# A change to a kernel

A Trainium2 kernel in raw Bass. Each change is traced through the code before it is run; then its result is given, and at the end why.

## The inputs

From the reference program:

~~~python
D_MODEL = 1024
BATCH = 1
SEQ = 1024
DEPTH = 1
DEC_BATCH = 8
DEC_SEQ = 1
PAST_LEN = 2048
PAGE_SIZE = 128
HEAD_DIM = 64
RET_WIDTH = D_MODEL // 2
RET_HEADS = RET_WIDTH // HEAD_DIM
NSA_WIDTH = D_MODEL - RET_WIDTH
NSA_HEADS = NSA_WIDTH // HEAD_DIM
NSA_KV_HEADS = 2
NSA_GROUP = NSA_HEADS // NSA_KV_HEADS
KV_WIDTH = NSA_KV_HEADS * HEAD_DIM
MIX_WIDTH = RET_WIDTH + NSA_WIDTH
N_BRANCH = 3
IN_SPLITS = (RET_WIDTH, RET_WIDTH, RET_WIDTH, RET_WIDTH, NSA_WIDTH,
             KV_WIDTH, KV_WIDTH, KV_WIDTH, KV_WIDTH, KV_WIDTH, KV_WIDTH,
             NSA_HEADS * N_BRANCH)
IN_WIDTH = 4 * RET_WIDTH + NSA_WIDTH + 6 * KV_WIDTH + NSA_HEADS * N_BRANCH
D_FF = 4 * D_MODEL
CMP_BLOCK = 64
CMP_HIDDEN = HEAD_DIM
N_SELECT = 16
WINDOW = 512
Q_BLOCK = 128
RET_CHUNK = 128
ROPE_BASE = 10000.0
EPS = 1e-6
NEG = -1e30
SCALE = HEAD_DIM ** -0.5
kernel_name = 'hymba_retnet_nsa_step'
~~~

The reference program's inputs, by name, type and shape:

~~~text
x_prompt: float32 [1, 1024, 1024]
x_sample: float32 [8, 1, 1024]
state_ret: float32 [1, 8, 8, 64, 64]
cache_cmp_k: float32 [1, 160, 128, 2, 64]
cache_cmp_v: float32 [1, 160, 128, 2, 64]
cache_sel_k: float32 [1, 160, 128, 2, 64]
cache_sel_v: float32 [1, 160, 128, 2, 64]
cache_win_k: float32 [1, 8, 512, 2, 64]
cache_win_v: float32 [1, 8, 512, 2, 64]
page_table: int32 [8, 16]
ln_pre_mix: float32 [1, 1024]
w_in: float32 [1, 1024, 3352]
ret_gn_w: float32 [1, 512]
cmp_pos_k: float32 [1, 64, 64]
cmp_w1_k: float32 [1, 64, 64, 64]
cmp_w2_k: float32 [1, 64, 64]
cmp_pos_v: float32 [1, 64, 64]
cmp_w1_v: float32 [1, 64, 64, 64]
cmp_w2_v: float32 [1, 64, 64]
w_o: float32 [1, 1024, 1024]
ln_post_mix: float32 [1, 1024]
ln_pre_ffn: float32 [1, 1024]
w_up: float32 [1, 1024, 4096]
w_down: float32 [1, 4096, 1024]
ln_post_ffn: float32 [1, 1024]
~~~

## The kernel

This version passes the check below. Parts that the changes do not touch are left out, as marked.

~~~python
import math
from contextlib import ExitStack
import numpy as np
import concourse.bass as bass
from concourse import mybir
ALU = mybir.AluOpType
ACT = mybir.ActivationFunctionType
AX = mybir.AxisListType
F32 = mybir.dt.float32
F32R = mybir.dt.float32r
BF16 = mybir.dt.bfloat16
I32 = mybir.dt.int32
P = 128
D_MODEL, SEQ, DEC = 1024, 1024, 8
HD = 64
RH, NH, G, R = 8, 8, 2, 4
PAST, PAGE, WIN = 2048, 128, 512
# ... lines 18 to 23 left out
TOK = SEQ + DEC
TN = TOK // 3
KT = D_MODEL // P
NB = SEQ // P
# ... lines 28 to 31 left out
ROWS = DEC * NH
CP = 40
_COLS = [("ident", P), ("perm", P), ("headmean", P), ("ones", P), ("causal", P), ("winlow", P),
         ("cos", TOK), ("sin", TOK), ("inner", RH * P), ("qdec", 4 * P), ("kdec", RH), ("cdec", 4),
         ("gamma", 4), ("cmpbias", NB * CP), ("cmpvalid", NB * CP),
# ... lines 37 to 46 left out
def constants():
# ... lines 48 to 63 left out
    pos = np.concatenate([np.arange(SEQ), np.full(DEC, PAST)]).astype(np.float32)
# ... lines 65 to 77 left out
    place = np.arange(CP)
    block = np.where(place % 32 < NB, 2 * (place % 32) + place // 32, SEQ)
# ... lines 80 to 83 left out
    own = row[:, None] // R == np.arange(DEC * G)[None, :]
# ... lines 85 to 89 left out
    put("headrows", row[:, None] // R == row[None, :] // R)
# ... lines 91 to 115 left out
class Memory:
    def __init__(self, nc):
# ... lines 118 to 154 left out
        self.kcpT = self.place("cmp_kT_prompt", [P, G, CP], F32, lo + 2048)
        self.vcs = self.place("cmp_v_decoded", [P, 4, P], F32, lo + 2400 - 32)
        self.vcp = self.place("cmp_v_prompt", [CP, P], F32, lo + 4416)
# ... lines 158 to 172 left out
    def __init__(self, ctx, m, ps, x_hi=None, x_lo=None):
        self.m, self.ps = m, ps
# ... lines 175 to 214 left out
def stage_prepare(nc, m, ps, io):
    with Stage(nc, "prep") as ctx:
# ... lines 217 to 230 left out
        def span(h):
            return (slice(0, 512), slice(512, 1024), slice(SEQ, TOK))[h]
# ... lines 233 to 250 left out
        def _(act):
            act.wait_ge(xs_loaded, 16)
            act.activation(junk[0:DEC, :], xs[:], ACT.Square, accum_out=sums[0:DEC, NB:NB + 1]).then_inc(squares, 1)
            for t in range(NB):
# ... lines 255 to 257 left out
                act.activation(junk[:], x[:, t, :], ACT.Square, accum_out=sums[:, t:t + 1]).then_inc(squares, 1)
# ... lines 259 to 309 left out
def stage_project(nc, m, ps, io):
    with Stage(nc, "proj") as ctx:
# ... lines 312 to 320 left out
        qd = m.place("ret_q_decayed", [P, SEQ], F32, o)
# ... lines 322 to 367 left out
        def _(pe):
            w.start(pe)
            pe.sem_inc(out_copied, 3)
            with pe.Fori(0, 4) as j:
# ... lines 372 to 386 left out
                pe.transpose(ps[0:DEC, 3, 0:P], kT[:, SEQ:TOK], m.c("ident"))
                pe.transpose(ps[0:DEC, 3, P:2 * P], vT[:, SEQ:TOK], m.c("ident")).then_inc(turned, 1)
# ... lines 389 to 401 left out
                def scores(i):
                    if i >= 2:
                        pe.wait_ge(scores_masked, j * 8 + (i - 1))
                    for h in range(2):
                        rows = slice(h * HD, (h + 1) * HD)
                        last = pe.matmul(ps[:, 3 - 2 * (i % 2) + h, 0:P], kT[rows, i * P:(i + 1) * P],
                                         qT[rows, i * P:(i + 1) * P], start=True, stop=True)
                    last.then_inc(scores_made, 1)
                pe.wait_ge(dec_state, j * 2 + 2)
                pe.wait_ge(w.bank_free, j * 12 + (3 + 12))
                scores(0)
                for b in range(DEC):
                    for h in range(2):
                        rows = slice(h * HD, (h + 1) * HD)
                        last = pe.matmul(ps[rows, 5, b:b + 1], s_new[rows, b, :], qT[rows, SEQ + b:SEQ + b + 1],
# ... lines 417 to 420 left out
                for i in range(NB):
                    if i + 1 < NB:
                        scores(i + 1)
# ... lines 424 to 436 left out
            for c in range(7):
# ... lines 438 to 443 left out
                pe.transpose(ps[0:DEC, 5, 0:P], tmpF[:, SEQ:TOK], m.c("ident")).then_inc(feat_turned, 1)
        @block.scalar
        def _(act):
# ... lines 447 to 450 left out
            with act.Fori(0, 4) as j:
# ... lines 452 to 469 left out
                for n, (cols, src) in enumerate(((slice(SEQ, TOK), ps[:, 5, 0:DEC]), (slice(0, 512), ps[:, 6, :]),
                                                 (slice(512, SEQ), ps[:, 7, :]))):
# ... lines 472 to 486 left out
        def _(dve):
# ... lines 488 to 491 left out
            with dve.Fori(0, 4) as j:
# ... lines 493 to 509 left out
                dve.tensor_tensor(qd[:].rearrange("p (b n) -> p b n", n=P), qT[:, 0:SEQ].rearrange("p (b n) -> p b n", n=P),
# ... lines 511 to 596 left out
def stage_decode(nc, m, ps, io):
    with Stage(nc, "dec") as ctx:
# ... lines 599 to 609 left out
        A = m.A
# ... lines 611 to 630 left out
        col = m.place("dec_columns", [ROWS, 16], F32, o + 2976)
# ... lines 632 to 713 left out
        def _(act):
            for n in range(5 * DEC):
# ... lines 716 to 719 left out
                if n == 3:
                    act.wait_ge(cmp_dve, 3)
                    act.activation(pc[:], pc[:], ACT.Exp, bias=col[:, 1:2], accum_out=col[:, 2:3]).then_inc(cmp_exp, 1)
# ... lines 723 to 725 left out
            act.activation(p[:, 0:PAST + 1], p[:, 0:PAST + 1], ACT.Exp, bias=col[:, 6:7], accum_out=col[:, 8:9]).then_inc(soft_exp, 1)
            act.wait_ge(soft_dve, 8)
            act.activation(p[:, PAST + 1:], p[:, PAST + 1:], ACT.Exp, bias=col[:, 7:8], accum_out=col[:, 9:10]).then_inc(soft_exp, 1)
# ... lines 729 to 734 left out
        def _(dve):
            dve.memset(qz[:], 0.0).then_inc(cleared, 1)
            for h in range(NH):
                src = m.nqT[(h % 2) * HD:(h % 2 + 1) * HD, h // 2, SEQ:TOK]
                dve.tensor_copy(qc[:, :, h], src).then_inc(q_ready, 1)
            dve.wait_ge(cleared, 1)
            for h in range(NH):
                g = h // R
                src = m.nqT[(h % 2) * HD:(h % 2 + 1) * HD, h // 2, SEQ:TOK]
                flat = qz[g * HD:(g + 1) * HD].rearrange("p b r -> p (b r)")
                dve.tensor_copy(flat[:, h:h + (ROWS + NH) * (DEC - 1) + 1:ROWS + NH], src).then_inc(q_ready, 1)
            for w, kd in enumerate((m.selkT, m.winkT)):
                for g in range(G):
                    dve.tensor_copy(knew[g * HD:(g + 1) * HD, w, :], kd[g * HD:(g + 1) * HD, g, SEQ:TOK]).then_inc(q_ready, 1)
# ... lines 749 to 754 left out
            step.done(dve.tensor_reduce(col[:, 0:1], pc[:], AX.X, ALU.max))
            step.fence(dve)
            step.done(dve.tensor_scalar(col[:, 1:2], col[:, 0:1], -1.0, None, ALU.mult))
            dve.wait_ge(cmp_exp, 1)
            dve.reciprocal(col[:, 3:4], col[:, 2:3]).then_inc(soft_dve, 1)
            dve.wait_ge(soft_dve, 1)
            step.done(dve.tensor_scalar(pc[:], pc[:], col[:, 3:4], None, ALU.mult))
# ... lines 762 to 764 left out
            step.done(dve.tensor_reduce(imp[:, 0, :].rearrange("p (h q) -> p h q", h=2),
                                        halves[:].rearrange("p (h b q g) -> p h q b g", h=2, b=4, g=G), AX.XY, ALU.add))
# ... lines 767 to 778 left out
            step.done(dve.tensor_reduce(imp[:, 2, :], gt[:], AX.X, ALU.add))
# ... lines 780 to 794 left out
            soft.done(dve.tensor_reduce(col[:, 4:5], p[:, 0:PAST + 1], AX.X, ALU.max))
            soft.fence(dve)
            soft.done(dve.tensor_scalar(col[:, 6:7], col[:, 4:5], -1.0, None, ALU.mult))
            soft.done(dve.tensor_reduce(col[:, 5:6], p[:, PAST + 1:], AX.X, ALU.max))
            soft.fence(dve)
            soft.done(dve.tensor_scalar(col[:, 7:8], col[:, 5:6], -1.0, None, ALU.mult))
            soft.done(dve.tensor_scalar(pc[:], pc[:], gates[:, 0:1], None, ALU.mult))
            for w, cols in enumerate((slice(0, PAST + 1), slice(PAST + 1, PAST + WIN + 2))):
                dve.wait_ge(soft_exp, w + 1)
                soft.done(dve.reciprocal(col[:, 10 + w:11 + w], col[:, 8 + w:9 + w]))
                soft.fence(dve)
                soft.done(dve.tensor_scalar(p[:, cols], p[:, cols], col[:, 10 + w:11 + w], gates[:, 1 + w:2 + w], ALU.mult, ALU.mult))
# ... lines 807 to 809 left out
            for h in range(NH):
                g = h // R
                dve.tensor_copy(m.mixT[(h % 2) * HD:(h % 2 + 1) * HD, 4 + h // 2, SEQ:TOK],
                                ps[g * HD:(g + 1) * HD, 4, h:ROWS:NH]).then_inc(placed, 1)
def stage_compress(nc, m, ps, io):
    with Stage(nc, "comp") as ctx:
# ... lines 816 to 831 left out
        A = m.A
# ... lines 833 to 840 left out
        bias = m.small[:, 32:34]
# ... lines 842 to 933 left out
        def _(act):
# ... lines 935 to 943 left out
            for n, (kv, r) in enumerate(rounds):
# ... lines 945 to 949 left out
                act.activation(xh[:, 0:w], ps[:, 4 + n % 2, 0:w], ACT.Identity, bias=bias[:, kv:kv + 1]).then_inc(hidden_in, 1)
# ... lines 951 to 967 left out
        def _(dve):
            for u in range(len(units)):
                j, t = units[u]
                cols = slice(t * TN, (t + 1) * TN)
                o = m.mixT[:, j, cols]
                dve.wait_ge(mean_made, u + 1)
                dve.tensor_tensor(o, o, ps[:, u % 2, 0:TN], ALU.subtract).then_inc(centered, 1)
                dve.tensor_scalar(m.mixT[:, 4 + j, cols], m.mixT[:, 4 + j, cols], m.lnT[:, 32 + j:33 + j], None, ALU.mult).then_inc(norm_dve, 1)
                dve.wait_ge(var_made, u + 1)
                dve.tensor_scalar(rs[u % 2][:], ps[:, 2 + u % 2, 0:TN], EPS, None, ALU.add).then_inc(var_in, 1)
                dve.wait_ge(root_done, u + 1)
                dve.reciprocal(rs[u % 2][:], rs[u % 2][:]).then_inc(norm_dve, 1)
                dve.wait_ge(norm_dve, 4 * u + 2)
                dve.tensor_tensor(o, o, rs[u % 2][:], ALU.mult).then_inc(norm_dve, 1)
                dve.wait_ge(norm_dve, 4 * u + 3)
                dve.tensor_tensor(o, o, m.mixT[:, 4 + j, cols], ALU.mult).then_inc(norm_dve, 1)
            for n, (kv, r) in enumerate(rounds):
                w = 128 if r else 144
                if r == 0:
                    dve.wait_ge(hidden_made, n + 1)
                    dve.tensor_copy(bias[:, kv:kv + 1], ps[:, 4 + n % 2, 144:145]).then_inc(bias_ready, 1)
                dve.wait_ge(hidden_in, n + 1)
                dve.tensor_tensor(uh[:, 0:w], xh[:, 0:w], xh[:, 0:w], ALU.mult).then_inc(gelu_dve, 1)
                dve.wait_ge(gelu_dve, 4 * n + 1)
                dve.tensor_scalar(uh[:, 0:w], uh[:, 0:w], 0.044715, 1.0, ALU.mult, ALU.add).then_inc(gelu_dve, 1)
                dve.wait_ge(gelu_dve, 4 * n + 2)
                dve.tensor_tensor(uh[:, 0:w], uh[:, 0:w], xh[:, 0:w], ALU.mult).then_inc(gelu_dve, 1)
                dve.wait_ge(tanh_done, n + 1)
                if n:
                    dve.wait_ge(second_made, n)
                dve.scalar_tensor_tensor(hid[:, 0:w], uh[:, 0:w], 1.0, xh[:, 0:w], ALU.add, ALU.mult).then_inc(gelu_dve, 1)
def stage_attend(nc, m, ps, io):
    with Stage(nc, "att") as ctx:
        s = ctx.semaphore
        casts, sel_scores, win_scores, maxima = s("casts"), s("sel_scores"), s("win_scores"), s("maxima")
        exps, coef, cmp_valid = s("exps"), s("coef"), s("cmp_valid")
        scaled_sel, scaled_rest = s("scaled_sel"), s("scaled_rest")
        k_hi, k_lo, q_hi, q_lo, half_out = s("k_hi"), s("k_lo"), s("q_hi"), s("q_lo"), s("half_out")
        turned, copied = s("turned"), [s("copied_act"), s("copied_dve")]
        cmp_turned, cmp_copied, out_made, out_copied = s("cmp_turned"), s("cmp_copied"), s("out_made"), s("out_copied")
        PW = SEQ + WIN + P + CP
        p = [m.place(f"att_p{i}", [P, PW], F32, m.ring + 6816 * i) for i in range(3)]
        pcm = [m.place(f"att_p_cmp{i}", [P, R, CP], F32, m.ring + 20448 + 640 * i) for i in range(2)]
        col = m.place("att_columns", [P, 3, 12], F32, m.ring + 21728)
        bias_bf = m.place("att_cmp_bias", [P, NB, CP], BF16, m.ring + 21888)
        q_split = [m.place(f"att_q_split{i}", [P, NH // 2, 2, P], F32R, m.A + 57344 + 4096 * i) for i in range(2)]
        half = m.place("att_out_half", [HD, 4, P], F32, m.A + 65536)
        tok = (NB + 1) * P * 4
        o = m.N + 8 * TOK * 4
        sel_hi = m.place("sel_kT_hi", [P, G, SEQ], F32R, o)
        win_hi = m.place("win_kT_hi", [P, G, SEQ], F32R, o + 4 * tok)
        sel_lo = m.place("sel_kT_lo", [P, G, TOK], F32R, m.N + 4 * TOK * 4)
        win_lo = m.place("win_kT_lo", [P, G, TOK], F32R, m.N + 6 * TOK * 4)
        pT = [m.place(f"att_pT{i}", [P, 13, R, P], F32, m.A + 26624 * i) for i in range(2)]
        pcT = [m.place(f"att_p_cmpT{i}", [CP, R, P], F32, m.A + 53248 + 2048 * i) for i in range(2)]
        steps = [(i, g, r) for i in range(NB) for g in range(G) for r in range(R)]
        KW = WIN // P + 1
        def window(i):
            return max(0, i - KW + 1), i + 1
        groups, first_group = [], []
        for k, (i, g, r) in enumerate(steps):
            n = i + 1 + min(i + 1, KW)
            first_group.append(len(groups))
            groups += [(k, a, min(a + 4, n)) for a in range(0, n, 4)]
        first_group.append(len(groups))
        def block_cols(i, a):
            return slice(a * P, (a + 1) * P) if a <= i else slice(SEQ + (a - i - 1) * P, SEQ + (a - i) * P)
        block = ctx.enter_context(nc.Block())
        def copy_groups(k, which):
            i, g, r = steps[k]
            for n in range(first_group[k], first_group[k + 1]):
                _, a, b = groups[n]
                if n % 2 == which:
                    yield n, pT[(k // R) % 2][:, a:b, r, :], ps[:, 4 + which, 0:(b - a) * P].rearrange("p (a n) -> p a n", n=P)
        @block.tensor
        def _(pe):
            def keys(bank, g, a, w, hi, lo, q):
                for n, k in enumerate((hi, lo)):
                    if w == P:
                        last = pe.matmul(ps[:, bank, 0:2 * P].rearrange("p (a n) -> p a n", n=P), q,
                                         k[:, g, a:a + P].unsqueeze(1).broadcast_to([P, 2, P]), start=(n == 0), stop=(n == 1))
# ... lines 1049 to 1055 stand in the diff
                if g == 0 and r == 0:
                    pe.wait_ge(q_lo, 2 * i + 2)
                if k:
                    pe.wait_ge(exps, 3 * k - 2)
                for a in range(0, (i + 1) * P, 512):
# ... lines 1061 to 1066 stand in the diff
                for a in range(lo, hi, 4):
                    keys(2 + (a - lo) // 4, g, a * P, min(hi - a, 4) * P, win_hi, win_lo, q)
                    if a == lo and i >= KW - 1:
                        pe.matmul(ps[:, 2, 0:P], m.ident_bf[:], m.winlow_bf[:], start=False, stop=True, skip_group_check=True)
                    if a + 4 >= hi:
                        at = hi - 1 - lo
                        pe.matmul(ps[:, 2 + at // 4, (at % 4) * P:(at % 4 + 1) * P], m.ident_bf[:], m.causal_bf[:],
                                  start=False, stop=True, skip_group_check=True)
                rows = slice((h % 2) * HD, (h % 2 + 1) * HD)
                pe.matmul(ps[:, 3, 256:256 + CP], m.nqT[rows, h // 2, i * P:(i + 1) * P], m.kcpT[rows, g, :],
                          start=(i < KW - 1), stop=True, skip_group_check=True)
                pe.matmul(ps[:, 3, 256:256 + CP], m.ident_bf[:], bias_bf[:, i, :], start=False, stop=True,
                          skip_group_check=True).then_inc(win_scores, 1)
            def turn(k):
                i, g, r = steps[k]
                pe.wait_ge(scaled_sel, k + 1)
                pe.wait_ge(scaled_rest, 2 * (k + 1))
                for n in range(first_group[k], first_group[k + 1]):
                    _, a, b = groups[n]
                    if n >= 2:
                        pe.wait_ge(copied[n % 2], n // 2)
                    for x in range(a, b):
                        last = pe.transpose(ps[:, 4 + n % 2, (x - a) * P:(x - a + 1) * P], p[k % 3][:, block_cols(i, x)], m.c("ident"))
                    last.then_inc(turned, 1)
                if r == R - 1:
                    grp = k // R
                    if grp >= 2:
                        pe.wait_ge(out_copied, 2 * (grp - 1))
                    for x in range(R):
                        last = pe.transpose(ps[0:CP, 6 + grp % 2, x * P:(x + 1) * P], pcm[grp % 2][:, x, :], m.c("ident"))
                    last.then_inc(cmp_turned, 1)
            def output(grp):
                i, g, _ = steps[grp * R]
                n = i + 1 + min(i + 1, KW)
                lo, _ = window(i)
                last_group = first_group[(grp + 1) * R] - 1
                for x in (last_group - 1, last_group):
                    if x >= 0:
                        pe.wait_ge(copied[x % 2], x // 2 + 1)
                pe.wait_ge(cmp_copied, grp + 1)
                rows = slice(g * HD, (g + 1) * HD)
                out = [ps[e * HD:(e + 1) * HD, 6 + grp % 2, :] for e in range(2)]
                pe.matmul(out[1], m.vcp[:, rows], pcT[grp % 2][:], start=True, stop=False)
                for x in range(n):
                    v = m.sv_tok[:, x, rows] if x <= i else m.wv_tok[:, lo + x - i - 1, rows]
                    last = pe.matmul(out[x % 2], v, pT[grp % 2][:, x, :, :], start=(x == 0), stop=(x >= n - 2))
                last.then_inc(out_made, 1)
            pe.wait_ge(casts, 1)
# ... lines 1115 to 1123 stand in the diff
        @block.scalar
        def _(act):
            def split_q(i):
                for e in range(2):
                    rows = slice(e * HD, (e + 1) * HD)
                    act.activation(q_split[i % 2][rows, :, e, :], m.nqT[rows, :, i * P:(i + 1) * P], ACT.Copy).then_inc(q_hi, 1)
            act.activation(sel_hi[:], m.selkT[:, :, 0:SEQ], ACT.Copy).then_inc(k_hi, 1)
            act.activation(win_hi[:], m.winkT[:, :, 0:SEQ], ACT.Copy).then_inc(k_hi, 1)
            split_q(0)
            for k in range(len(steps) + 2):
                if k < len(steps):
                    i, g, r = steps[k]
                    grp = k // R
                    if k >= 3:
                        act.wait_ge(turned, first_group[k - 2])
                    if k >= 2 * R and r == 0:
                        act.wait_ge(cmp_turned, grp - 1)
                    c = col[:, k % 3, :]
                    act.wait_ge(maxima, 3 * k + 1)
# ... lines 1143 to 1154 stand in the diff
                    t = k - 2
                    for n, dst, src in copy_groups(t, 0):
                        act.wait_ge(turned, n + 1)
                        if t % R == 0 and t // R >= 2:
                            act.wait_ge(out_made, t // R - 1)
                        act.activation(dst, src, ACT.Copy).then_inc(copied[0], 1)
                    if t % R == R - 1:
# ... lines 1162 to 1167 stand in the diff
                for e in range(2):
                    rows, other = slice(e * HD, (e + 1) * HD), slice((1 - e) * HD, (2 - e) * HD)
                    dve.wait_ge(q_hi, 2 * i + e + 1)
                    dve.tensor_tensor(q_split[i % 2][other, :, e, :], m.nqT[rows, :, i * P:(i + 1) * P],
                                      q_split[i % 2][rows, :, e, :].bitcast(F32), ALU.subtract).then_inc(q_lo, 1)
            def add_halves(grp):
                i, g, _ = steps[grp * R]
                dve.wait_ge(out_made, grp + 1)
                if grp:
                    dve.wait_ge(out_copied, 2 * grp)
                dve.tensor_copy(half[:], ps[HD:P, 6 + grp % 2, :].rearrange("p (a n) -> p a n", n=P)).then_inc(half_out, 1)
                dve.wait_ge(half_out, grp + 1)
                for e in range(2):
                    dve.tensor_tensor(m.mixT[e * HD:(e + 1) * HD, 4 + 2 * g:6 + 2 * g, i * P:(i + 1) * P],
                                      ps[0:HD, 6 + grp % 2, :].rearrange("p (a e n) -> p e a n", e=2, n=P)[:, e],
                                      half[:].rearrange("p (a e) n -> p e a n", e=2)[:, e], ALU.add).then_inc(out_copied, 1)
            dve.tensor_copy(bias_bf[:], m.c("cmpbias").rearrange("p (a n) -> p a n", n=CP)).then_inc(casts, 1)
            for n, (k, hi, lo) in enumerate(((m.selkT, sel_hi, sel_lo), (m.winkT, win_hi, win_lo))):
                dve.wait_ge(k_hi, n + 1)
                dve.tensor_tensor(lo[:, :, 0:SEQ], k[:, :, 0:SEQ], hi[:].bitcast(F32), ALU.subtract).then_inc(k_lo, 1)
            split_q(0)
            for k in range(len(steps) + 2):
                if k < len(steps):
                    i, g, r = steps[k]
                    c = col[:, k % 3, :]
                    dve.wait_ge(sel_scores, k + 1)
                    if k >= 3:
# ... lines 1195 to 1203 stand in the diff
                    h = g * R + r
                    c = col[:, t % 3, :]
                    dve.wait_ge(exps, 3 * (t + 1))
                    dve.reciprocal(c[:, 6:9], c[:, 3:6]).then_inc(coef, 1)
                    dve.wait_ge(coef, 2 * t + 1)
                    dve.tensor_tensor(c[:, 9:12], c[:, 6:9], m.gate_tok[:, i, 3 * h:3 * h + 3], ALU.mult).then_inc(coef, 1)
                    dve.wait_ge(coef, 2 * t + 2)
                    w = (i + 1) * P
                    dve.tensor_scalar(p[t % 3][:, 0:w], p[t % 3][:, 0:w], c[:, 10:11], None, ALU.mult).then_inc(scaled_sel, 1)
                if k % 8 == 3 and k // 8 + 1 < NB:
                    split_q(k // 8 + 1)
                if k >= 2:
                    t = k - 2
                    for n, dst, src in copy_groups(t, 1):
                        dve.wait_ge(turned, n + 1)
# ... lines 1219 to 1224 stand in the diff
        @block.gpsimd
        def _(pool):
            for k, (i, g, r) in enumerate(steps):
                c = col[:, k % 3, :]
                pool.wait_ge(coef, 2 * k + 2)
                w = min(i + 1, KW) * P
                pool.tensor_scalar(p[k % 3][:, SEQ:SEQ + w], p[k % 3][:, SEQ:SEQ + w], c[:, 11:12], None, ALU.mult).then_inc(scaled_rest, 1)
                pc = pcm[(k // R) % 2][:, r, :]
                pool.tensor_tensor(pc, pc, m.c("cmpvalid")[:, i * CP:(i + 1) * CP], ALU.mult).then_inc(cmp_valid, 1)
                pool.wait_ge(cmp_valid, k + 1)
                pool.tensor_scalar(pc, pc, c[:, 9:10], None, ALU.mult).then_inc(scaled_rest, 1)
def rstd_tiles(m, ps, bank, acc, rep, sums_in, spread, mean_in, root, ready):
    def pe_part(pe):
        for t in range(3):
            sums_in(pe, t)
            pe.matmul(ps[:, bank + t, 0:TN], m.c("ones"), acc[:, t * TN:(t + 1) * TN], start=True, stop=True).then_inc(spread, 1)
    def dve_part(dve):
        for t in range(3):
            dve.wait_ge(spread, t + 1)
            dve.tensor_scalar(rep[:, t * TN:(t + 1) * TN], ps[:, bank + t, 0:TN], 1.0 / D_MODEL, EPS, ALU.mult,
                              ALU.add).then_inc(mean_in, 1)
        for t in range(3):
            dve.wait_ge(root, t + 1)
            dve.reciprocal(rep[:, t * TN:(t + 1) * TN], rep[:, t * TN:(t + 1) * TN]).then_inc(ready, 1)
    def act_part(act):
        for t in range(3):
            act.wait_ge(mean_in, t + 1)
            act.activation(rep[:, t * TN:(t + 1) * TN], rep[:, t * TN:(t + 1) * TN], ACT.Sqrt).then_inc(root, 1)
    return pe_part, act_part, dve_part
def stage_mix(nc, m, ps, io, h_rows):
    with Stage(nc, "mix") as ctx:
        s = ctx.semaphore
        w = Stream(ctx, m, ps)
        mix_hi, mix_lo = s("mix_hi"), s("mix_lo")
        x_loaded, xs_loaded = s("x_loaded"), s("xs_loaded")
        squared, summed = s("squared"), s("summed")
        spread1, mean1, root1, ready1 = s("spread1"), s("mean1"), s("root1"), s("ready1")
        spread2, mean2, root2, ready2 = s("spread2"), s("mean2"), s("root2"), s("ready2")
        x_turned, normed, h_ready, h_squared, h_summed = s("x_turned"), s("normed"), s("h_ready"), s("h_squared"), s("h_summed")
        scaled, n_hi, n_lo, h_stored = s("scaled"), s("n_hi"), s("n_lo"), s("h_stored")
        hT = m.place("mixed_then_h", [P, KT, TOK], F32, m.M)
        x = m.place("x_rows_again", [P, NB, D_MODEL], F32, m.N)
        xs = m.place("x_decoded_again", [DEC, D_MODEL], F32, m.N + 32768)
        o = m.N + 36864
        acc = m.place("square_sums", [P, TOK], F32, o)
        rep = m.place("rstd_everywhere", [P, TOK], F32, o + 4128)
        sq = [m.place(f"squares{i}", [P, TN], F32, o + 8256 + 1376 * i) for i in range(3)]
        acc2 = m.place("h_square_sums", [P, TOK], F32, o + 12384)
        tmp = [m.place(f"normed_h{i}", [P, 512], F32, o + 16512 + 2048 * i) for i in range(2)]
        nrm = [m.place(f"h_normed{i}", [P, TOK], F32, m.N + 4128 * i) for i in range(3)]
        src = io["w_o"][0].rearrange("(kt p) n -> p kt n", p=P)
        units = [(kt, h) for h in range(3) for kt in range(KT)]
        CH = KT
        def span(h):
            return (slice(0, 512), slice(512, 1024), slice(SEQ, TOK))[h]
        pe_rstd1, act_rstd1, dve_rstd1 = rstd_tiles(m, ps, 3, acc, rep, lambda pe, t: pe.wait_ge(summed, 3 * KT + 3),
                                                    spread1, mean1, root1, ready1)
        pe_rstd2, act_rstd2, dve_rstd2 = rstd_tiles(m, ps, 3, acc2, rep, lambda pe, t: pe.wait_ge(h_summed, len(units)),
                                                    spread2, mean2, root2, ready2)
        def add_h(dve, u):
            kt, h = units[u]
            cols = span(h)
            dve.wait_ge(h_squared, u + 1)
            if u:
                dve.wait_ge(h_summed, u)
            dve.tensor_tensor(acc2[:, cols], acc2[:, cols], tmp[u % 2][:, 0:cols.stop - cols.start], ALU.add).then_inc(h_summed, 1)
        block = ctx.enter_context(nc.Block())
        @block.sync
        def _(sp):
            sp.dma_start(x[:], io["x_prompt"][0].rearrange("(t p) d -> p t d", p=P)).then_inc(x_loaded, 16)
            sp.dma_start(xs[:], io["x_sample"][:, 0, :]).then_inc(xs_loaded, 16)
            with sp.Fori(0, CH // 2) as i:
                for t in range(2):
                    w.load(sp, i * 2 + t, t, src[:, :, bass.ds(i * (2 * P) + t * P, P)])
            for kt in range(KT):
                sp.wait_ge(h_ready, 2 * KT + kt + 1)
                sp.dma_start(h_rows[:, kt], hT[:, kt, :]).then_inc(h_stored, 16)
            sp.wait_ge(h_stored, 16 * KT)
        @block.tensor
        def _(pe):
# ... lines 1305 to 1496 left out
def stage_out(nc, m, ps, io, h_rows):
    with Stage(nc, "out") as ctx:
# ... lines 1499 to 1559 left out
        def _(pe):
            pe_rstd(pe)
            for u, (b, c) in enumerate(units):
# ... lines 1563 to 1565 left out
                cols = slice(b * P, (b + 1) * P) if b < NB else slice(SEQ, TOK)
# ... lines 1567 to 1574 left out
        ps = ctx.enter_context(nc.psum_tensor("psum", [P, 8, 512], F32))
# ... lines 1576 to 1587 left out
_ROWS_P, _ROWS_S = (1, 1, SEQ, G, HD), (1, DEC, 1, G, HD)
_OUTS = [("y_prompt", (1, SEQ, D_MODEL)), ("y_sample", (DEC, 1, D_MODEL)),
# ... lines 1590 to 1614 left out
~~~

## The check

Each version is built for the chip and then run in the instruction-level simulator with its race detector on. The run must end, and the outputs must be finite and agree with the reference within bounds. A version can fail by a data race, a semaphore race, a deadlock, NaN or inf, wrong values, a read of memory that it has not written, or a refusal by the build. The simulator fills memory that was never written with NaN and refuses most reads of bytes that still belong to an earlier tile.

## Change 1, to the kernel above

~~~diff
--- before.py
+++ after.py
@@ -1049,7 +1049,7 @@
                     else:
                         last = pe.matmul(ps[:, bank, 0:w], q, k[:, g, a:a + w], start=(n == 0), stop=(n == 1))
                 return last
-            def scores(k):
+            def sel_keys(k):
                 i, g, r = steps[k]
                 h = g * R + r
                 q = q_split[i % 2][:, h // 2, h % 2, :]
@@ -1061,6 +1061,10 @@
                     keys(a // 512, g, a, min(512, (i + 1) * P - a), sel_hi, sel_lo, q)
                 pe.matmul(ps[:, i // 4, (i % 4) * P:(i % 4 + 1) * P], m.ident_bf[:], m.causal_bf[:], start=False, stop=True,
                           skip_group_check=True).then_inc(sel_scores, 1)
+            def other_keys(k):
+                i, g, r = steps[k]
+                h = g * R + r
+                q = q_split[i % 2][:, h // 2, h % 2, :]
                 if k:
                     pe.wait_ge(exps, 3 * k)
                 lo, hi = window(i)
@@ -1115,9 +1119,11 @@
             pe.wait_ge(k_lo, 2)
             for k in range(len(steps) + 2):
                 if k < len(steps):
-                    scores(k)
+                    sel_keys(k)
                 if k >= 2:
                     turn(k - 2)
+                if k < len(steps):
+                    other_keys(k)
                 if k % R == 3 and k > R:
                     output(k // R - 1)
             output(len(steps) // R - 1)
@@ -1143,12 +1149,6 @@
                     w = (i + 1) * P
                     act.activation(p[k % 3][:, 0:w], ps[:, 0:2, :].rearrange("p a n -> p (a n)")[:, 0:w], ACT.Exp,
                                    bias=c[:, 1:2], accum_out=c[:, 4:5]).then_inc(exps, 1)
-                    act.wait_ge(maxima, 3 * k + 3)
-                    w = min(i + 1, KW) * P
-                    act.activation(p[k % 3][:, SEQ:SEQ + w], ps[:, 2:4, :].rearrange("p a n -> p (a n)")[:, 0:w], ACT.Exp,
-                                   bias=c[:, 2:3], accum_out=c[:, 5:6]).then_inc(exps, 1)
-                    act.activation(pcm[grp % 2][:, r, :], ps[:, 3, 256:256 + CP], ACT.Exp, bias=c[:, 0:1],
-                                   accum_out=c[:, 3:4]).then_inc(exps, 1)
                 if k % 8 == 2 and k // 8 + 1 < NB:
                     split_q(k // 8 + 1)
                 if k >= 2:
@@ -1162,6 +1162,13 @@
                         grp = t // R
                         act.wait_ge(cmp_turned, grp + 1)
                         act.activation(pcT[grp % 2][:], ps[0:CP, 6 + grp % 2, :].rearrange("p (a n) -> p a n", n=P), ACT.Copy).then_inc(cmp_copied, 1)
+                if k < len(steps):
+                    act.wait_ge(maxima, 3 * k + 3)
+                    w = min(i + 1, KW) * P
+                    act.activation(p[k % 3][:, SEQ:SEQ + w], ps[:, 2:4, :].rearrange("p a n -> p (a n)")[:, 0:w], ACT.Exp,
+                                   bias=c[:, 2:3], accum_out=c[:, 5:6]).then_inc(exps, 1)
+                    act.activation(pcm[grp % 2][:, r, :], ps[:, 3, 256:256 + CP], ACT.Exp, bias=c[:, 0:1],
+                                   accum_out=c[:, 3:4]).then_inc(exps, 1)
         @block.vector
         def _(dve):
             def split_q(i):
@@ -1195,9 +1202,6 @@
                         dve.wait_ge(scaled_sel, k - 2)
                         dve.wait_ge(scaled_rest, 2 * (k - 2))
                     dve.tensor_reduce(c[:, 1:2], ps[:, 0:2, :].rearrange("p a n -> p (a n)")[:, 0:(i + 1) * P], AX.X, ALU.max, negate=True).then_inc(maxima, 1)
-                    dve.wait_ge(win_scores, k + 1)
-                    dve.tensor_reduce(c[:, 2:3], ps[:, 2:4, :].rearrange("p a n -> p (a n)")[:, 0:min(i + 1, KW) * P], AX.X, ALU.max, negate=True).then_inc(maxima, 1)
-                    dve.tensor_reduce(c[:, 0:1], ps[:, 3, 256:256 + CP], AX.X, ALU.max, negate=True).then_inc(maxima, 1)
                 if 1 <= k <= len(steps):
                     t = k - 1
                     i, g, r = steps[t]
@@ -1219,6 +1223,12 @@
                         if t % R == 0 and t // R >= 2:
                             dve.wait_ge(out_made, t // R - 1)
                         dve.tensor_copy(dst, src).then_inc(copied[1], 1)
+                if k < len(steps):
+                    i, g, r = steps[k]
+                    c = col[:, k % 3, :]
+                    dve.wait_ge(win_scores, k + 1)
+                    dve.tensor_reduce(c[:, 2:3], ps[:, 2:4, :].rearrange("p a n -> p (a n)")[:, 0:min(i + 1, KW) * P], AX.X, ALU.max, negate=True).then_inc(maxima, 1)
+                    dve.tensor_reduce(c[:, 0:1], ps[:, 3, 256:256 + CP], AX.X, ALU.max, negate=True).then_inc(maxima, 1)
                 if k % R == 0 and k > R:
                     add_halves(k // R - 2)
             add_halves(len(steps) // R - 1)
~~~

### Trace

1. The hunks, in order.
- Hunks 1–2: `scores(k)` splits into `sel_keys(k)` (banks 0–1, `sel_scores`) and `other_keys(k)` (banks 2–3, wait `exps >= 3k`, `win_scores`).
- Hunk 3: TensorE trip k becomes `sel_keys(k)`, `turn(k-2)`, `other_keys(k)`, `output`.
- Hunks 4–5: on ScalarE the window and compressed Exp, with `wait_ge(maxima, 3k+3)`, move behind `split_q`, the group copies and the `pcT` copy.
- Hunks 6–7: on VectorE the two reduces over banks 2–3, with `wait_ge(win_scores, k+1)`, move behind the coefficient block, `split_q` and the group copies.
- No new buffer, shape, operand or semaphore.

2. Python names. `other_keys` rebuilds `i, g, r, h, q`. In the moved ScalarE block `i`, `r`, `c` still come from `steps[k]`. `grp` is set to `k // R` at the top, but between that line and the moved block now stands `grp = t // R` under `if t % R == R - 1`, with t = k−2. That holds for k = 5, 9, 13, …, 61 (r = 1). At k = 5, t = 3, `grp` becomes 0 where step 5 belongs to group 1. The moved `act.activation(pcm[grp % 2][:, r, :], ...)` then writes `pcm[0][:, 1, :]` instead of `pcm[1][:, 1, :]`. At k = 9 it writes `pcm[1][:, 1]` instead of `pcm[0][:, 1]`; at k = 61 `grp` = 14 gives `pcm[0]` instead of `pcm[1]`. VectorE's moved block reloads `i` and `c` from `steps[k]`, undoing `i, g, r = steps[t]`.

3. Semaphore counts. `maxima` is still raised in the order sel(k), win(k), cmp(k), so 3k+1 and 3k+3 keep their meaning. `exps` keeps the same order: 3k−2 is the sel Exp of step k−1, 3k the last Exp of step k−1. Each has a single incrementing engine.

4. Is there a cycle before k = 5, or at all? Within trip k:
- TensorE `sel_keys(k)` needs ScalarE's sel Exp of k−1. `turn(k-2)` needs `scaled_sel >= k-1` (VectorE trip k−1) and `scaled_rest >= 2(k-1)` (GpSimd step k−2, behind `coef` of VectorE trip k−1), plus copies of groups n−2.
- VectorE trip k: sel reduce needs `sel_scores >= k+1`; the coefficients of k−1 need `exps >= 3k`, the end of ScalarE trip k−1, which needs `maxima >= 3k` from the end of VectorE trip k−1. The copies need `turned` from `turn(k-2)`; the moved reduces need `other_keys(k)`, which follows `turn(k-2)` and waits for `exps >= 3k`.
- ScalarE trip k: sel Exp, copies, then `maxima >= 3k+3`.
- Copies of `turn(k-2)` groups on both engines now precede the waits on `other_keys(k)`, matching TensorE's order.
- The copy waits `out_made >= t//R - 1` at k = 10 ask for 1; `output(0)` is issued at the end of TensorE trip 7. `turn(11)` in trip 13 needs `out_copied >= 2`, from `add_halves(0)` in VectorE trip 8. `output(0)` needs `cmp_copied >= 1`, ScalarE trip 5, before its moved block.
- `q_lo >= 4` at k = 8 comes from VectorE trip 3, which needs `q_hi` from ScalarE trip 2.
Every wait points to an earlier trip or an earlier place in the same trip, so all engines advance.

5. Banks 2–3. `other_keys(k)` writes after `exps >= 3k`; those Exps waited for `maxima >= 3k`, so both readers of step k−1 have finished. VectorE reads after `win_scores >= k+1`, ScalarE after `maxima >= 3k+3`. The three engines take the banks in turn. Banks 0–1 keep `exps >= 3k-2`, untouched.

6. `p[k%3]` and `col`. The moved window Exp still follows `wait_ge(turned, first_group[k-2])`, which covers the transposes of step k−3. The moved reduces write `c[:, 2:3]` and `c[:, 0:1]`, last read by the Exps of k−3; VectorE has passed `exps >= 3k` in the same trip for k ≥ 1. `q_split[0]` is overwritten by ScalarE's `split_q(2)` in trip 10, last read by `other_keys(7)`; ScalarE trip 7 waited `maxima >= 24`, behind `win_scores >= 8`. VectorE's half waits on `q_hi`. All closed.

7. Is the misplaced write at k = 5 a race? `pcm[0][:, 1, :]` was written by ScalarE trip 1, scaled by GpSimd step 1, and read by the transposes of `turn(3)`. `turn(3)` waits `scaled_rest >= 8`, then raises `cmp_turned` to 1 on its last transpose. ScalarE trip 5 runs `act.wait_ge(cmp_turned, grp + 1)` with `grp` = 0 just before the moved block. The Trainium skill, TensorE page, states that matmuls complete in program order, so the increment covers all four transposes. The stray write is ordered behind every earlier access. The next access, the stray-free write would have come at k = 9, but that one goes to `pcm[1]`.

8. Who writes `pcm[1][:, 1, :]` before its first read? GpSimd step 5 takes `pc = pcm[(k // R) % 2][:, r, :]` = `pcm[1][:, 1, :]` and, after `coef >= 12`, runs `pool.tensor_tensor(pc, pc, cmpvalid, ALU.mult)`. ScalarE writes to `pcm[1]` at k = 4 (row 0), 6 (row 2), 7 (row 3); row 1 is first written at k = 9. So no instruction has written these 160 bytes per partition under the name `att_p_cmp1`, at `m.ring + 20448 + 640 + 160` = `m.ring + 21248` to 21408. GpSimd step 5 cannot be delayed past k = 9: ScalarE trip 9's stray write waits `cmp_turned >= 2` from `turn(7)`, which waits `scaled_rest >= 16`. The read of unwritten bytes happens on every schedule.

9. What do those bytes hold? The tile is placed by `m.place` inside the region `m.ring`, and `stage_attend` follows four stages of which `stage_project` streams weights through `w`. The body of `place` and the stream's placement are left out, so whether offset 21248 was used earlier cannot be shown. If the bytes belong to an earlier tile, the simulator refuses the read at GpSimd step 5. If never written, they are NaN; if the read is let through, NaN times `cmpvalid` stays NaN even at zero and goes through `turn(7)` into `pcT[1]`, `output(1)` and `mixT`. Either way the first faulty event is a read of memory this tile has not written.

10. Later trips. From group 2 on, row 1 holds the Exp of another step: GpSimd step 9 reads `pcm[0][:, 1]`, written at k = 5 for the other `g`. This is ordered through `exps` and `coef` and gives finite but wrong values, well after step 8's fault.

11. Weighing. No cycle was found, the counts hold, and the moved PSUM reads are closed by `win_scores` and `maxima`. The overwritten `grp` is certain: at k = 5 the compressed probabilities land in the wrong buffer, and GpSimd step 5 reads `pcm[1][:, 1, :]` before anything writes it. That read ranks first; NaN in the prompt output would follow only if the read is let through, and wrong values come last. The forecast is a failure by a read of memory not written under this tile's name.

Verdict before the run: it reads memory that it has not written, or goes out of bounds (chance of passing: 2 in 100).

### Result

The version read memory that it had not written, or went out of bounds.

~~~text
RuntimeError: Attempt to read data for sbuf tensor att_p_cmp1_9075 (id: 91) accessed memory that's potentially conflicting with
  - wlo1_61 (line 161, 
~~~

## Trying a fix

Steps 2 and 8 found this fault: `att_p_cmp1` in the message is `pcm[1]`, whose row 1 GpSimd step 5 reads unwritten, because `grp = t // R` redirects ScalarE's moved Exp. The message is cut after `wlo1_61 (line 161,`; that name is the earlier tile whose bytes conflict.

~~~diff
--- before.py
+++ after.py
@@ -1168,5 +1168,5 @@
                     act.activation(p[k % 3][:, SEQ:SEQ + w], ps[:, 2:4, :].rearrange("p a n -> p (a n)")[:, 0:w], ACT.Exp,
                                    bias=c[:, 2:3], accum_out=c[:, 5:6]).then_inc(exps, 1)
-                    act.activation(pcm[grp % 2][:, r, :], ps[:, 3, 256:256 + CP], ACT.Exp, bias=c[:, 0:1],
+                    act.activation(pcm[(k // R) % 2][:, r, :], ps[:, 3, 256:256 + CP], ACT.Exp, bias=c[:, 0:1],
                                    accum_out=c[:, 3:4]).then_inc(exps, 1)
         @block.vector
~~~

Indexing with `k // R` gives every step the row that GpSimd scales, including k = 5, 9 and 61. The `cmp_turned` wait at r = 0 still covers reuse of `pcm`, and no count or space changes. The remaining risk is an ordering fault in the moved blocks that the first fault hid; the waits on `exps`, `maxima` and `turned` appear to close those, so a pass is likely. Chance of passing: 88 in 100.

The patched version passed the check.

The run confirms that `pcm[(k // R) % 2]` cures the fault at every step, and the outputs agree with the reference; the patched version was not run on a chip. The patch adds no wait, gives up no part of the change and leaves the moved blocks where they stand. Renaming the lagging `grp` in its assignment `grp = t // R`, in `act.wait_ge(cmp_turned, grp + 1)` and in the `pcT` copy would serve as well.

## Why change 1 failed

The rule comes from Python: a name holds its last assignment, and the ScalarE loop body uses `grp` for two groups, that of k and that of t. In the kernel before the change, the compressed Exp stood ahead of `grp = t // R`, so it still saw `k // R`. A chip would be harmed (not run): it would scale stale bytes as probabilities, and from group 2 on row 1 would hold another step's values.

The trace in hindsight. Steps 2 and 8 decided it. Step 9 rested on left-out lines and left open whether the bytes were an earlier tile's or never written; the message settles it: they still belonged to an earlier tile, so the read was refused before any NaN arose. The wrong values of step 10 have the same source, and the patched version's outputs agree with the reference. Its pass in the simulator also agrees with the checks of steps 3 to 6.

To carry over. When a block is moved within a Python loop body, check every name it uses against the assignments that now stand before it, especially names reused for a lagging index such as `t = k - 2`. Then confirm that the writer and the reader on the other engine still select the same buffer.
